# Rework of the kernel's opening: interleaved first two key-projection chunks with a half-piece start, and the semaphores and handovers around them

A Trainium2 kernel in raw Bass, reviewed for correctness before it was run.

## The reference

~~~python
import math
import jax, jax.numpy as jnp
from jax import lax
import numpy as np
D_MODEL = 2048
BATCH = 1
SEQ = 256
DEPTH = 2
MEM_LEN = 256
N_EVEN = (DEPTH + 1) // 2
N_ODD = DEPTH // 2
WIDTH_A = D_MODEL // 2
WIDTH_B = D_MODEL // 2
POOL_WINDOWS = (2, 4, 8, 16)
N_POOL_GROUPS = len(POOL_WINDOWS)
POOL_GROUP = WIDTH_A // N_POOL_GROUPS
HGRN_HEAD_DIM = 128
HGRN_HEADS = WIDTH_B // HGRN_HEAD_DIM
HGRN_CHUNK = 32
SB_HEAD_DIM = 128
SB_HEADS = D_MODEL // SB_HEAD_DIM
SB_BLOCK = 128
XA_HEADS = 4
XA_HEAD_DIM = D_MODEL // XA_HEADS
EVEN_IN = 2 * WIDTH_A + 4 * WIDTH_B
ODD_IN = 4 * D_MODEL
EPS = 1e-6
kernel_name = 'hybrid_pool_hgrn2_stickbreak_block'
def rms_norm(x, g):
    xf = x.astype(jnp.float32)
    y = xf * lax.rsqrt(jnp.mean(xf * xf, axis=-1, keepdims=True) + EPS)
    return (y * g.astype(jnp.float32)).astype(x.dtype)
def pool_mixer(u, w, scale):
    B, S, _ = u.shape
    ug = u.astype(jnp.float32).reshape(B, S, N_POOL_GROUPS, POOL_GROUP)
    cs = jnp.cumsum(ug, axis=1)
    pooled = []
    for gi, win in enumerate(POOL_WINDOWS):
        c = cs[:, :, gi]
        shifted = jnp.pad(c, ((0, 0), (win, 0), (0, 0)))[:, :S]
        cnt = jnp.minimum(jnp.arange(1, S + 1), win).astype(jnp.float32)
        pooled.append((c - shifted) / cnt[None, :, None])
    mixed = jnp.stack(pooled, axis=2) - ug
    y = jnp.einsum('bsgc,gcd->bsgd', mixed, w.astype(jnp.float32))
    y = y.reshape(B, S, WIDTH_A) * scale.astype(jnp.float32)
    return y.astype(u.dtype)
def hgrn2(q, f_logit, inp, lb, norm_g):
    B, S, _ = q.shape
    H, D, C = HGRN_HEADS, HGRN_HEAD_DIM, HGRN_CHUNK
    N = S // C
    f32 = jnp.float32
    f = lb + (1.0 - lb) * jax.nn.sigmoid(f_logit.astype(f32))
    logf = jnp.log(f)
    k = 1.0 - f
    def heads(t):
        return t.astype(f32).reshape(B, N, C, H, D).transpose(0, 3, 1, 2, 4)
    qh, kh, ih, lfh = heads(q), heads(k), heads(inp), heads(logf)
    bcum = jnp.cumsum(lfh, axis=3)
    q_t = qh * jnp.exp(bcum)
    k_t = kh * jnp.exp(-bcum)
    causal = jnp.tril(jnp.ones((C, C), dtype=bool))
    scores = jnp.where(causal, jnp.einsum('bhncd,bhnsd->bhncs', q_t, k_t), 0.0)
    o_intra = jnp.einsum('bhncs,bhnsv->bhncv', scores, ih)
    b_last = bcum[:, :, :, -1]
    k_end = kh * jnp.exp(b_last[:, :, :, None, :] - bcum)
    U = jnp.einsum('bhnsd,bhnsv->bhndv', k_end, ih)
    decay = jnp.exp(b_last)
    def step(state, xs):
        d, u = xs
        return d[..., None] * state + u, state
    s0 = jnp.zeros((B, H, D, D), f32)
    _, s_prev = lax.scan(step, s0, (decay.transpose(2, 0, 1, 3), U.transpose(2, 0, 1, 3, 4)))
    s_prev = s_prev.transpose(1, 2, 0, 3, 4)
    o = o_intra + jnp.einsum('bhncd,bhndv->bhncv', q_t, s_prev)
    o = o.transpose(0, 2, 3, 1, 4).reshape(B, S, H, D)
    o = o * lax.rsqrt(jnp.mean(o * o, axis=-1, keepdims=True) + EPS)
    o = o * norm_g.astype(f32).reshape(H, D)
    return o.reshape(B, S, WIDTH_B).astype(q.dtype)
def stick_breaking_attention(q, k, v):
    S = q.shape[2]
    scale = 1.0 / math.sqrt(SB_HEAD_DIM)
    outs = []
    for blk in range(S // SB_BLOCK):
        t0, t1 = blk * SB_BLOCK, (blk + 1) * SB_BLOCK
        qb, kb, vb = q[:, :, t0:t1], k[:, :, :t1], v[:, :, :t1]
        z = jnp.einsum('bhtd,bhsd->bhts', qb, kb).astype(jnp.float32) * scale
        mask = jnp.arange(t1)[None, :] < jnp.arange(t0, t1)[:, None]
        log_beta = jax.nn.log_sigmoid(z)
        log_keep = jnp.where(mask, jax.nn.log_sigmoid(-z), 0.0)
        rev = jnp.cumsum(log_keep[..., ::-1], axis=-1)[..., ::-1] - log_keep
        A = jnp.where(mask, jnp.exp(log_beta + rev), 0.0)
        outs.append(jnp.einsum('bhts,bhsd->bhtd', A.astype(vb.dtype), vb))
    return jnp.concatenate(outs, axis=2)
def cross_attention(h, m, wq, wkv, wo):
    B, S, _ = h.shape
    M = m.shape[1]
    q = (h @ wq).reshape(B, S, XA_HEADS, XA_HEAD_DIM)
    k, v = jnp.split(m @ wkv, 2, axis=-1)
    k = k.reshape(B, M, XA_HEADS, XA_HEAD_DIM)
    v = v.reshape(B, M, XA_HEADS, XA_HEAD_DIM)
    s = jnp.einsum('bshd,bmhd->bhsm', q, k).astype(jnp.float32) / math.sqrt(XA_HEAD_DIM)
    p = jax.nn.softmax(s, axis=-1).astype(v.dtype)
    o = jnp.einsum('bhsm,bmhd->bshd', p, v).reshape(B, S, D_MODEL)
    return o @ wo
def setup_inputs(seed: int = 0) -> dict:
    key = jax.random.key(seed)
    ks = jax.random.split(key, 20)
    f32 = jnp.float32
    nrm = lambda k, shape, s: jax.random.normal(k, shape, f32) * s
    return {
        'x': nrm(ks[0], (BATCH, SEQ, D_MODEL), 1.0),
        'mem': nrm(ks[1], (BATCH, MEM_LEN, D_MODEL), 1.0),
        'norm_mix_g': 1.0 + nrm(ks[2], (DEPTH, D_MODEL), 0.02),
        'norm_xa_g': 1.0 + nrm(ks[3], (DEPTH, D_MODEL), 0.02),
        'norm_mem_g': 1.0 + nrm(ks[4], (DEPTH, D_MODEL), 0.02),
        'final_norm_g': 1.0 + nrm(ks[5], (D_MODEL,), 0.02),
        'w_in_even': nrm(ks[6], (N_EVEN, D_MODEL, EVEN_IN), D_MODEL ** -0.5),
        'pool_w': nrm(ks[7], (N_EVEN, N_POOL_GROUPS, POOL_GROUP, POOL_GROUP), POOL_GROUP ** -0.5),
        'pool_scale': 1.0 + nrm(ks[8], (N_EVEN, WIDTH_A), 0.02),
        'hgrn_lower_bounds': nrm(ks[9], (N_EVEN + 1, WIDTH_B), 0.1),
        'hgrn_norm_g': 1.0 + nrm(ks[10], (N_EVEN, WIDTH_B), 0.02),
        'w_out_even': nrm(ks[11], (N_EVEN, WIDTH_A + WIDTH_B, D_MODEL), (WIDTH_A + WIDTH_B) ** -0.5),
        'w_in_odd': nrm(ks[12], (N_ODD, D_MODEL, ODD_IN), D_MODEL ** -0.5),
        'w_out_odd': nrm(ks[13], (N_ODD, D_MODEL, D_MODEL), D_MODEL ** -0.5),
        'xa_wq': nrm(ks[14], (DEPTH, D_MODEL, D_MODEL), D_MODEL ** -0.5),
        'xa_wkv': nrm(ks[15], (DEPTH, D_MODEL, 2 * D_MODEL), D_MODEL ** -0.5),
        'xa_wo': nrm(ks[16], (DEPTH, D_MODEL, D_MODEL), D_MODEL ** -0.5),
    }
def reference(x, mem, norm_mix_g, norm_xa_g, norm_mem_g, final_norm_g,
              w_in_even, pool_w, pool_scale, hgrn_lower_bounds, hgrn_norm_g, w_out_even,
              w_in_odd, w_out_odd, xa_wq, xa_wkv, xa_wo):
    B, S, _ = x.shape
    lb_table = jnp.cumsum(jax.nn.softmax(hgrn_lower_bounds.astype(jnp.float32), axis=0), axis=0)
    for l in range(DEPTH):
        h = rms_norm(x, norm_mix_g[l])
        if l % 2 == 0:
            e = l // 2
            u = h @ w_in_even[e]
            a_in, a_gate, b_q, b_f, b_i, b_gate = jnp.split(u, 6, axis=-1)
            y_a = pool_mixer(a_in, pool_w[e], pool_scale[e]) * jax.nn.silu(a_gate)
            y_b = hgrn2(b_q, b_f, b_i, lb_table[e], hgrn_norm_g[e]) * jax.nn.silu(b_gate)
            x = x + jnp.concatenate([y_a, y_b], axis=-1) @ w_out_even[e]
        else:
            o = l // 2
            u = h @ w_in_odd[o]
            q, k, v, gate = jnp.split(u, 4, axis=-1)
            sh = lambda t: t.reshape(B, S, SB_HEADS, SB_HEAD_DIM).transpose(0, 2, 1, 3)
            att = stick_breaking_attention(sh(q), sh(k), sh(v))
            att = att.transpose(0, 2, 1, 3).reshape(B, S, D_MODEL)
            x = x + (att * jax.nn.silu(gate)) @ w_out_odd[o]
        hx = rms_norm(x, norm_xa_g[l])
        hm = rms_norm(mem, norm_mem_g[l])
        x = x + cross_attention(hx, hm, xa_wq[l], xa_wkv[l], xa_wo[l])
    return rms_norm(x, final_norm_g)
_drawn_inputs = setup_inputs
def setup_inputs(seed=0):
    import zlib
    import numpy as np
    out = dict(_drawn_inputs(seed))
    spreads = {}
    factors = {'norm_xa_g': 8.0,
     'norm_mem_g': 8.0,
     'final_norm_g': 2.742,
     'pool_scale': 8.0,
     'hgrn_norm_g': 7.436}
    for name, (base, spread) in spreads.items():
        noise = np.random.default_rng([zlib.crc32(name.encode()), seed]).standard_normal(out[name].shape)
        drawn = base * np.exp(spread * noise) if base else spread * noise
        out[name] = __import__('jax').numpy.asarray(drawn.astype(out[name].dtype))
    for name, factor in factors.items():
        out[name] = (out[name] * factor).astype(out[name].dtype)
    return out
~~~

## The kernel before

This version passed the check below.

Parts that the change does not touch are left out, as marked.

~~~python
from contextlib import ExitStack
import concourse.bass as bass
from concourse import mybir
ALU = mybir.AluOpType
ACT = mybir.ActivationFunctionType
AX = mybir.AxisListType
F32 = mybir.dt.float32
F32R = mybir.dt.float32r
P = 128
D = 2048
S = 256
KT = D // P
CH = 256
NP = 4
KP = KT // NP
EPS = 1e-6
HC = 32
NHC = S // HC
HEAD = 128
XA_HEADS = 4
XA_SCALE = float(D // XA_HEADS) ** -0.5
SB_SCALE = float(HEAD) ** -0.5
WIDTH = D // 2
BIG = 3.0e38
WINDOWS = (2, 4, 8, 16)
PAD = 16
PARAMS = {}
# ... lines 28 to 30 left out
N_PARAMS = sum(n for _, n in PARAMS.values())
CONSTS = {}
# ... lines 33 to 35 left out
N_CONSTS = sum(n for _, n in CONSTS.values())
C_KV0, C_POOL, C_GATE, C_HGRN, C_OUT0, C_XQ0, C_OX0 = 0, 16, 20, 24, 40, 48, 56
C_KV1, C_SB, C_OUT1, C_XQ1, C_OX1, C_END = 64, 80, 112, 120, 128, 136
FINAL_BANK = {(0, 0): 4, (0, 1): 5, (1, 0): 0, (1, 1): 1, (0, 2): 6, (0, 3): 3, (1, 2): 2, (1, 3): 7}
FINAL_ORDER = {rq: n for n, rq in enumerate(FINAL_BANK)}
def build(nc, x, mem, params, consts, inv_count, pool_w, w_in_even, w_out_even, w_in_odd, w_out_odd,
          xa_wq, xa_wkv, xa_wo, out, stop=None):
    with ExitStack() as ctx:
        def sb(name, shape, dt=F32):
            return ctx.enter_context(nc.sbuf_tensor(name, shape, dt))
        def sem(name):
            return ctx.enter_context(nc.semaphore(name))
# ... lines 48 to 65 left out
        SCR = 8192
        scratch = sb("scratch", [P, SCR])
        ps = ctx.enter_context(nc.psum_tensor("ps", [P, 8, 512], F32))
        def prm(name, a=0, n=None):
            o, m = PARAMS[name]
            return par[:, o + a:o + a + (n or m)]
# ... lines 72 to 103 left out
        hg_st = view(6144, 2, NHC - 1, P)
        out_xg = view(7168, 2, S)
        xq_q, xq_e = view(0, 4, S), view(1024, 2, S)
        sb_q, sb_k, sb_v, sb_sg = view(0, 2, S), view(512, 2, S), view(1024, 2, S), view(1536, 2, S)
        sb_l, sb_sp, sb_a = view(2048, 2, 3 * P), view(2816, 2, 3 * P), view(3584, 2, 3 * P)
        sb_rc, sb_at = view(4352, 2, 3 * P), view(5120, 2, 3 * P)
        par_in, const_in, x_in, pool_in, out_done = (sem(n) for n in ("par_in", "const_in", "x_in", "pool_in", "out_done"))
        mem_in = [sem(f"mem_in{p}") for p in range(NP)]
        raw_in = [sem(f"raw_in{p}") for p in range(NP)]
        hi_ready = sem("hi_ready")
        lo_ready = sem("lo_ready")
        piece_done = sem("piece_done")
        evac_done = sem("evac_done")
        xpair_ready = sem("xpair_ready")
        ypair_ready = sem("ypair_ready")
        names = """in_sq in_added in_hi first_hi zero_ready tile_done tile_x xt_done eps_ready acc_ready acc_zero stats_done rs_raw rs_root rs_ready mem_keys
            lb_a lb_b lb_c lb_d lb_ready prod_ready cs_ready diff_ready diff_scaled mixed_ready pool_g pool_sig_ready pool_gs pool_mm pool_y
            y_hi hg_logit hg_sig hg_f0 hg_f1 hg_logf hg_bcum hg_exps hg_d hg_kexp hg_keys hg_ktr hg_kcopy hg_values
            hg_u hg_state hg_query hg_scores hg_scores_m hg_omm hg_osq hg_otr hg_r0 hg_r1 hg_gate hg_gsig hg_gg0 hg_gg1 hg_y0 hg_y1
            x_half x_sq xg_ready xg_hi
            xa_q xa_qhi xa_qlo xa_khi xa_klo xa_vhi xa_vlo xa_ptlo xa_scores xa_max xa_exp xa_rs xa_p xa_ptr xa_pt xa_pv xa_hi
            sb_qr sb_kr sb_z sb_abs sb_exp sb_ln sb_sp0 sb_sp1 sb_cum sb_log sb_tr sb_at sb_aexp sb_am sb_vr sb_av sb_gate sb_gsig sb_gg sb_y
            fin_tr cs_zero""".split()
        s = {n: sem(n) for n in names}
        fin_out = [[sem(f"fin_out{half}{r}") for r in range(2)] for half in range(2)]
        block = ctx.enter_context(nc.Block())
        def wview(w):
            return w.rearrange("(k p) n -> p k n", p=P)
        W_ine, W_oute, W_ino, W_outo = (wview(w[0]) for w in (w_in_even, w_out_even, w_in_odd, w_out_odd))
        W_q, W_kv, W_o = ([wview(w[l]) for l in range(2)] for w in (xa_wq, xa_wkv, xa_wo))
        @block.sync
        def _(sp):
            def load_chunk(c, w, col):
                for p in range(NP):
                    sp.wait_ge(lo_ready, c * 4 + (p + 1))
                    sp.dma_start(raw[:, p], w[:, KP * p:KP * (p + 1), bass.ds(col, CH)]).then_inc(raw_in[p], 16)
            def plain(c0, w, n_chunks, first=0):
                with sp.Fori(first, n_chunks // 2, 1) as it:
                    for j in range(2):
                        load_chunk(it * 2 + (c0 + j), w, it * (2 * CH) + j * CH)
            def wide(c0, w):
                for e in range(4):
                    for half in range(2):
                        for p in range(NP):
                            c, k = c0 + 8 + 2 * e + half, 8 * half + 2 * p
                            sp.wait_ge(lo_ready, c * 4 + (p + 1))
                            sp.dma_start(raw[:, p].rearrange("p (a b) n -> p a (b n)", a=2),
                                         w[:, k:k + 2, D + e * 2 * CH:D + (e + 1) * 2 * CH]).then_inc(raw_in[p], 16)
            def load_memory(p):
                sp.dma_start(xkT[:, KP * p:KP * (p + 1), :], mem[:, KP * p:KP * (p + 1), :]).then_inc(mem_in[p], 16)
            def load_piece(c, p, w, col):
                sp.wait_ge(lo_ready, c * 4 + (p + 1))
                sp.dma_start(raw[:, p], w[:, KP * p:KP * (p + 1), col:col + CH]).then_inc(raw_in[p], 16)
            for p in range(NP):
                load_memory(p)
                load_piece(0, p, W_kv[0], 0)
            for p in range(NP):
                load_piece(1, p, W_kv[0], 1 * CH)
                if p == 1:
                    sp.dma_start(cst[:], consts).then_inc(const_in, 16)
            for p in range(NP):
                load_piece(2, p, W_kv[0], 2 * CH)
                sp.dma_start(xT[:, KP * p:KP * (p + 1), :], x[:, KP * p:KP * (p + 1), :]).then_inc(x_in, 16)
            for p in range(NP):
                load_piece(3, p, W_kv[0], 3 * CH)
            plain(C_KV0, W_kv[0], 8, first=2)
            wide(C_KV0, W_kv[0])
            sp.wait_ge(s["acc_ready"], 2)
            sp.dma_start(pool_inv, inv_count).then_inc(pool_in, 16)
            sp.dma_start(pool_wt, pool_w[0].rearrange("g (t p) d -> p (g t) d", p=P)).then_inc(pool_in, 16)
            plain(C_POOL, W_ine, 8)
            with sp.Fori(0, 4, 1) as it:
                for j, base in enumerate((3, 4, 2, 5)):
                    load_chunk(it * 4 + (C_HGRN + j), W_ine, it * CH + base * WIDTH)
            plain(C_OUT0, W_oute, 8)
            plain(C_XQ0, W_q[0], 8)
            plain(C_OX0, W_o[0], 8)
            sp.wait_ge(s["xa_scores"], XA_HEADS)
            for p in range(NP):
                load_memory(p)
# ... lines 184 to 191 left out
            for half in range(2):
                for r in range(2):
                    cols = slice(half * D // 2, (half + 1) * D // 2)
                    sp.wait_ge(fin_out[half][r], 2)
                    sp.dma_start(out[0, r * P:(r + 1) * P, cols], xv[:, r, cols]).then_inc(out_done, 16)
            sp.wait_ge(out_done, 64)
        @block.tensor
        def _(pe):
            mm, tr = nc.tensor.matmul, nc.tensor.transpose
            def piece(c, parity, p, operand, mode, ready=None, evacuated=1):
                if p == 0:
                    pe.wait_ge(evac_done, c + evacuated)
                pe.wait_ge(lo_ready, c * 4 + (p + 5))
                if ready is not None:
                    pe.wait_ge(ready[0], ready[1] + 2 * (p + 1))
                still, move = (wpair, operand) if mode == "T" else (operand, wpair)
                for k in range(KP * p, KP * (p + 1)):
# ... lines 209 to 211 left out
                    for j in range(2):
                        last = mm(ps[:, 2 * parity + j, S:2 * S], still[:, k, 1, j * P:(j + 1) * P], move[:, k, 0],
                                  start=False, stop=(k == KT - 1))
                last.then_inc(piece_done, 1)
            def chunk(c, parity, operand, mode, ready=None, hooks=(), evacuated=1):
                for p in range(NP):
                    piece(c, parity, p, operand, mode, ready, evacuated)
                    for at, work in hooks:
                        if at == p:
                            work()
            def stats(n, columns=False):
                pe.wait_ge(s["acc_ready"], n)
                if n > 1:
                    pe.wait_ge(s["rs_raw"], n - 1)
                bank = ps[:, 7, :]
                last = mm(bank[:, 0:S], ones, acc[:, 0, :], start=True, stop=not columns, skip_group_check=True)
# ... lines 228 to 285 left out
            def attend_hooks(base, h, at):
                n = h + (base + 1)
                def scores():
                    pe.wait_ge(s["xa_klo"], n)
                    pe.wait_ge(ypair_ready, h * 2 + (40 if base else 16))
                    for half in range(2):
                        pe.wait_ge(s["xa_qlo"], n * 2 + (half - 1))
                        for r in range(2):
                            for k in range(2 * half, 2 * half + 2):
# ... lines 295 to 314 left out
                                          start=(m == 0 and v_part == p_part), stop=(m == v_part == 1),
                                          skip_group_check=True)
                        if b % 2:
                            last.then_inc(s["xa_pv"], 1)
                return ((at, scores), (at + 1, turn), (at + 2, mix_values))
            def xq_stage(c0, base, x_ready, n_stats):
                chunk(c0, 0, xpair, "T", x_ready, hooks=((3, lambda: stats(n_stats)),))
                chunk(c0 + 1, 1, xpair, "T")
                with pe.Fori(1, XA_HEADS, 1) as it:
                    attend(base, it - 1, it * 2 + c0, xpair, None, at=1)
                    chunk(it * 2 + (c0 + 1), 1, xpair, "T")
            pe.nop().then_inc(piece_done, 4)
            pe.wait_ge(s["zero_ready"], 1)
            for n in range(9):
                mm(ps[:, 7, 0:S], sq[:, 0, 0:P], sq[:, 1, :], start=True, stop=True, skip_group_check=True)
            chunk(0, 0, ypair, "T", (ypair_ready, 0))
            chunk(1, 1, ypair, "T", hooks=((1, lambda: (
                pe.wait_ge(const_in, 16),
                stats(1, columns=True))),))
            kv(C_KV0, first=1)
            for c in range(C_POOL, C_GATE):
                if c == C_POOL:
                    chunk(c, 0, xpair, "T", (xpair_ready, 0), ((3, lambda: stats(2, columns=True)),), evacuated=0)
                else:
                    chunk(c, c % 2, xpair, "T")
            def pool_product(g):
                def work():
                    pe.wait_ge(pool_in, 32)
                    pe.wait_ge(s["mixed_ready"], g + 1)
                    if g >= 2:
                        pe.wait_ge(s["pool_y"], 2 * (g - 1))
                    for b in range(2):
                        for t in range(2):
                            last = mm(ps[:, 4 + g % 2, b * S:(b + 1) * S], pool_wt[:, g, t, b * P:(b + 1) * P],
                                      pool_u[:, 2 * g + t, :], start=(t == 0), stop=(t == 1), skip_group_check=True)
# ... lines 350 to 449 left out
            def column_sums(part, start, stop):
# ... lines 451 to 453 left out
                return last
            pe.wait_ge(s["acc_ready"], 6)
            column_sums(acc[:, 0, :], True, False)
            pe.wait_ge(s["xg_ready"], 24 + 6)
# ... lines 458 to 461 left out
            pe.wait_ge(s["x_sq"], 24 + 9)
            column_sums(sq[:, 1, :], False, True).then_inc(s["stats_done"], 1)
            pe.wait_ge(evac_done, C_END + 1)
            transpose_block(1, 0)
            transpose_block(1, 1)
            transpose_block(0, 2)
            pe.wait_ge(s["tile_x"], 2)
            pe.wait_ge(s["xg_ready"], 24 + 8)
            transpose_block(0, 3)
            transpose_block(1, 2)
            pe.wait_ge(s["rs_raw"], 6)
            transpose_block(1, 3)
        @block.scalar
        def _(act):
            fn = nc.scalar.activation
            def split_hi(c, p, later=0):
                act.wait_ge(raw_in[p], c * 16 + 16)
                act.wait_ge(piece_done, c * 4 + (p + 1 + later))
                fn(wpair[:, KP * p:KP * (p + 1), 0, :], raw[:, p], ACT.Copy).then_inc(hi_ready, 1)
            def slot(c, steps=(), convert=True, swapped=False):
                for p in range(NP):
                    if convert:
                        split_hi(c + 1, p, 1 if swapped and p == NP - 1 else 0)
                    for at, work in steps:
                        if at == p:
                            work()
            def rs_root(n, dst=rs, width=S + 2):
                act.wait_ge(s["rs_raw"], n)
                fn(dst[:, 0:width], dst[:, 0:width], ACT.Sqrt).then_inc(s["rs_root"], 1)
            def squares(src, p):
                fn(in_sq[:, p, :], src[:, KP * p:KP * (p + 1), :].rearrange("p k n -> p (k n)"),
                   ACT.Square).then_inc(s["in_sq"], 1)
            def features_hi(dst, src, gain, p, n=KP):
                for k in range(KP * p, KP * p + n):
                    last = fn(dst[:, k, 0, :], src[:, k, :], ACT.Copy, scale=prm(gain, k, 1))
                last.then_inc(s["in_hi"], 1)
            def out_stage(c0, heads=None, pair=True, steps=(), after=None):
                def hi(it, j):
                    def work():
                        act.wait_ge(s["xg_ready"], n_xg + it * 2 + (j + 1))
                        k = it * 4 + 2 * j
                        fn(xpair[:, bass.ds(k, 2), 0, :], out_xg, ACT.Copy).then_inc(s["xg_hi"], 1)
                    return work
                n_xg = xg_count[0]
                xg_count[0] += 8
                if heads is not None:
                    steps = attend(heads, XA_HEADS - 1, at=0)
                slot(c0, steps + (((3, hi(0, 0)),) if pair else ()), swapped=bool(steps))
                slot(c0 + 1, ((3, hi(0, 1)),) if pair else ())
                with act.Fori(1, 4 if after is None else 3, 1) as it:
                    for j in range(2):
# ... lines 513 to 517 left out
            def attend(base, h, at):
# ... lines 519 to 525 left out
                def values_hi():
                    act.wait_ge(s["xa_pv"], (n - 1) * 2)
                    fn(xq_v[:, :, 0], xv[:, :, bass.ds(h * 512, 512)], ACT.Copy).then_inc(s["xa_vhi"], 1)
                def copy_pt():
                    act.wait_ge(s["xa_ptr"], n)
                    fn(xq_pt[:, :, 0], ps[:, 5, :].rearrange("p (a b) -> p a b", a=2), ACT.Copy).then_inc(s["xa_pt"], 1)
                def hi():
                    for b in range(2):
                        act.wait_ge(s["xa_pv"], n * 2 + (b - 1))
                        fn(ypair[:, bass.ds(h * 4 + 2 * b, 2), 0, :],
                           ps[:, 6 + b, :].rearrange("p (a b) -> p a b", a=2), ACT.Copy).then_inc(s["xa_hi"], 1)
                return ((at, exps), (at, values_hi), (at + 1, copy_pt), (at + 2, hi))
            def keys_hi(base, h):
                def work():
                    act.wait_ge(s["xa_scores"], h + base)
                    fn(ypair[:, bass.ds(h * 4, 4), 0, :], xkT[:, bass.ds(h * 4, 4), :], ACT.Copy).then_inc(s["xa_khi"], 1)
                return work
            def xq_stage(c0, base, n_stats):
                slot(c0, ((3, lambda: rs_root(n_stats, width=S)),))
                slot(c0 + 1, ((2, keys_hi(base, 0)),))
                with act.Fori(1, XA_HEADS, 1) as it:
                    slot(it * 2 + c0, attend(base, it - 1, at=1))
                    slot(it * 2 + (c0 + 1), ((2, keys_hi(base, it)),))
            act.dma_start(par[:], params).then_inc(par_in, 16)
            act.wait_ge(s["eps_ready"], 1)
            fn(xa_sum[:, 0:1], eps, ACT.Copy)
            act.wait_ge(par_in, 16)
            for p in range(NP):
                act.wait_ge(mem_in[p], 16)
                features_hi(ypair, xkT, "mem0", p, KP // 2 if p == 0 else KP)
                split_hi(0, p)
            slot(0, tuple((p, lambda p=p: squares(xkT, p)) for p in range(NP)))
            def bounds():
                act.wait_ge(s["lb_a"], 2)
                fn(lb_t0, lb_t0, ACT.Exp)
                fn(lb_t1, lb_t1, ACT.Exp).then_inc(s["lb_b"], 1)
            def x_hi(p):
                def work():
                    act.wait_ge(x_in, 64)
                    features_hi(xpair, xT, "mix0", p)
                return work
            def x_squares(p):
                def work():
                    act.wait_ge(s["acc_ready"], 1)
                    squares(xT, p)
                return work
            slot(1, ((0, lambda: rs_root(1, mrs)),))
            slot(2)
            slot(3, tuple((p, x_hi(p)) for p in range(NP)))
            slot(4, tuple((p, x_squares(p)) for p in range(NP)))
            slot(5)
            with act.Fori(3, C_POOL // 2, 1) as it:
                for j in range(2):
                    slot(it * 2 + j)
            bounds()
            for c in range(C_POOL, C_GATE):
                slot(c, ((3, lambda: rs_root(2)),) if c == C_POOL else ())
            for g in range(4):
                def gate_sigmoid():
                    act.wait_ge(s["pool_g"], g + 1)
                    fn(pool_sig, tmp[:, g % 2], ACT.Sigmoid).then_inc(s["pool_sig_ready"], 1)
                    act.wait_ge(s["pool_y"], 2 * (g + 1))
                    fn(ypair[:, 2 * g:2 * g + 2, 0, :], tmp[:, g % 2], ACT.Copy).then_inc(s["y_hi"], 1)
                slot(C_GATE + g, ((3, gate_sigmoid),))
            def hgrn(it, pipelined):
# ... lines 591 to 597 left out
                def exps():
                    act.wait_ge(s["hg_bcum"], it + 1)
                    fn(hg_eb, hg_b, ACT.Exp)
                    fn(hg_kt, hg_b, ACT.Exp, scale=-1.0).then_inc(s["hg_exps"], 1)
                def key_exp():
                    act.wait_ge(s["hg_d"], it + 1)
                    fn(hg_ke, hg_ke, ACT.Exp).then_inc(s["hg_kexp"], 1)
                def key_copy():
                    act.wait_ge(s["hg_ktr"], it + 1)
                    fn(hg_ken.rearrange("p a b -> p (a b)"), ps[:, 4, :], ACT.Copy).then_inc(s["hg_kcopy"], 1)
                def gate():
                    act.wait_ge(s["hg_gate"], it + 1)
# ... lines 610 to 615 left out
            def hgrn_tail(it, at, turn_at):
                def output_squares():
# ... lines 618 to 622 left out
                    act.wait_ge(s["hg_osq"], it + 1)
                    fn(hg_rs, hg_ss, ACT.Ln, scale=1.0 / HEAD, bias=eps).then_inc(s["hg_r0"], 1)
                    act.wait_ge(s["hg_r0"], it + 1)
                    fn(hg_rs, hg_rs, ACT.Exp, scale=-0.5).then_inc(s["hg_r1"], 1)
                def output_hi():
                    act.wait_ge(s["hg_y1"], it + 1)
                    fn(ypair[:, bass.ds(it * 2 + 8, 2), 0, :], hg_o, ACT.Copy).then_inc(s["y_hi"], 1)
                return ((at, output_squares), (turn_at, output_hi))
            hgrn(0, False)
# ... lines 632 to 647 left out
            with act.Fori(0, 8, 1) as it:
# ... lines 649 to 663 left out
                def turned():
                    for h in range(2):
                        act.wait_ge(s["sb_tr"], it * 2 + (h + 1))
                        fn(sb_at[:, h, :], ps[:, 4 + h, 0:3 * P], ACT.Copy).then_inc(s["sb_at"], 1)
                def gate():
                    act.wait_ge(s["sb_gate"], it + 1)
                    fn(sb_sg, tmp[:, 1], ACT.Sigmoid).then_inc(s["sb_gsig"], 1)
                    act.wait_ge(s["sb_y"], it + 1)
                    fn(ypair[:, bass.ds(it * 2, 2), 0, :], tmp[:, 1], ACT.Copy).then_inc(s["y_hi"], 1)
                c = it * 4 + C_SB
                slot(c)
# ... lines 675 to 679 left out
            def last_squares():
                act.wait_ge(s["xt_done"], 24 + 7)
                for j in range(2):
                    act.wait_ge(s["tile_x"], j + 1)
                    fn(sq[:, j, :], xT[:, KT - 2 + j, :], ACT.Square).then_inc(s["x_sq"], 1)
            out_stage(C_OX1, heads=XA_HEADS, pair=False, after=((3, last_squares),))
            act.wait_ge(s["rs_raw"], 6)
            fn(rs_col, rs_col, ACT.Sqrt).then_inc(s["rs_root"], 1)
            act.wait_ge(s["rs_ready"], 6)
            for half in range(2):
                for r in range(2):
                    q = 2 * half
                    act.wait_ge(s["fin_tr"], FINAL_ORDER[r, q] + 1)
                    fn(xv[:, r, q * 512:(q + 1) * 512], ps[:, FINAL_BANK[r, q], :], ACT.Copy,
                       scale=rs_col[:, r:r + 1]).then_inc(fin_out[half][r], 1)
        @block.vector
        def _(dve):
            v = nc.vector
            END = "end"
            def split_lo(c, p):
                dve.wait_ge(hi_ready, c * 4 + (p + 1))
                kp = slice(KP * p, KP * (p + 1))
                v.tensor_tensor(wpair[:, kp, 1, :], raw[:, p], wpair[:, kp, 0, :].bitcast(F32),
                                ALU.subtract).then_inc(lo_ready, 1)
            def slot(c, steps=(), convert=True):
                for p in range(NP):
# ... lines 706 to 710 left out
                    for at, work in steps:
                        if at == p:
                            work()
            def take(c, parity, dst):
                dve.wait_ge(piece_done, c * 4 + 8)
                v.tensor_reduce(dst, ps[:, 2 * parity:2 * parity + 2, :].rearrange("p j (h n) -> p j n h", h=2),
                                AX.X, ALU.add).then_inc(evac_done, 1)
                dve.wait_ge(evac_done, c + 3)
            def rs_step(n, dst=rs, columns=True):
                dve.wait_ge(s["stats_done"], n)
                width = S + 2 if columns else S
                v.tensor_scalar(dst[:, 0:width], ps[:, 7, 0:width], 1.0 / D, EPS, ALU.mult, ALU.add).then_inc(s["rs_raw"], 1)
                dve.wait_ge(s["rs_root"], n)
                v.reciprocal(dst[:, 0:width], dst[:, 0:width]).then_inc(s["rs_ready"], 1)
                dve.wait_ge(s["rs_ready"], n)
            def features_lo(dst, src, gain, p, hi0, done):
                dve.wait_ge(s["in_hi"], hi0 + p + 1)
                for k in range(KP * p, KP * (p + 1)):
                    last = v.scalar_tensor_tensor(dst[:, k, 1, :], src[:, k, :], prm(gain, k, 1),
                                                  dst[:, k, 0, :].bitcast(F32), ALU.mult, ALU.subtract)
                last.then_inc(done, 2)
            def add_squares(n, p):
                dve.wait_ge(s["in_sq"], n * NP + p + 1)
                v.tensor_tensor(in_sq[:, 0, :], in_sq[:, 0, :], in_sq[:, p, :], ALU.add).then_inc(s["in_added"], 1)
                dve.wait_ge(s["in_added"], n * NP + p)
            def fold_squares(n):
                v.tensor_tensor(in_sq[:, 0, 0:2 * S], in_sq[:, 0, 0:2 * S], in_sq[:, 0, 2 * S:4 * S],
                                ALU.add).then_inc(s["in_added"], 1)
                dve.wait_ge(s["in_added"], n * NP + NP)
                v.tensor_tensor(acc[:, 0, :], in_sq[:, 0, 0:S], in_sq[:, 0, S:2 * S], ALU.add).then_inc(s["acc_ready"], 1)
            def keys(c0, it, j):
                def work():
                    take(it * 2 + (c0 + j), j, tmp[:, j])
                    v.tensor_tensor(xkT[:, bass.ds(it * 4 + 2 * j, 2), :], tmp[:, j], mrs_row2, ALU.mult).then_inc(s["mem_keys"], 1)
                return work
            def kv(c0, first):
                with dve.Fori(first, 4, 1) as it:
                    for j in range(2):
                        slot(it * 2 + (c0 + j), ((END, keys(c0, it, j)),))
                for e in range(4):
                    c = c0 + 8 + 2 * e
                    def values(e=e, c=c):
                        dve.wait_ge(piece_done, (c + 1) * 4 + 8)
                        for r in range(2):
                            v.tensor_scalar(xv[:, r, e * 2 * CH:(e + 1) * 2 * CH], ps[:, 2 * (e % 2) + r, :],
                                            mrs[:, S + r:S + r + 1], None, ALU.mult).then_inc(evac_done, 1)
                    slot(c)
                    slot(c + 1, ((END, values),))
            def attend(base, h, at):
# ... lines 760 to 770 left out
                def lo():
                    for b in range(2):
                        dve.wait_ge(s["xa_hi"], n * 2 + (b - 1))
                        v.tensor_tensor(ypair[:, bass.ds(h * 4 + 2 * b, 2), 1, :],
                                        ps[:, 6 + b, :].rearrange("p (a b) -> p a b", a=2),
                                        ypair[:, bass.ds(h * 4 + 2 * b, 2), 0, :].bitcast(F32),
                                        ALU.subtract).then_inc(ypair_ready, 1)
                def values_lo():
                    dve.wait_ge(s["xa_vhi"], n)
                    v.tensor_tensor(xq_v[:, :, 1], xv[:, :, bass.ds(h * 512, 512)], xq_v[:, :, 0].bitcast(F32),
                                    ALU.subtract).then_inc(s["xa_vlo"], 1)
                def turned_lo():
                    dve.wait_ge(s["xa_pt"], n)
                    v.tensor_tensor(xq_pt[:, :, 1], ps[:, 5, :].rearrange("p (a b) -> p a b", a=2),
                                    xq_pt[:, :, 0].bitcast(F32), ALU.subtract).then_inc(s["xa_ptlo"], 1)
                return ((at, softmax), (at, values_lo), (at + 1, turned_lo), (at + 2, lo))
            def xq_stage(c0, base, n_stats):
                def query(it, j):
                    def work():
                        take(it * 2 + (c0 + j), j, tmp[:, j])
                        v.scalar_tensor_tensor(xq_q[:, 2 * j:2 * j + 2, :], tmp[:, j], XA_SCALE, rs_row2,
# ... lines 792 to 795 left out
                def split_query(it, j):
                    def work():
                        n = (it + base) * 2 + (j + 1)
                        pair = xq_qp[:, 2 * j:2 * j + 2]
# ... lines 800 to 803 left out
                        v.tensor_tensor(pair[:, :, 1, :], xq_q[:, 2 * j:2 * j + 2, :], pair[:, :, 0, :].bitcast(F32),
                                        ALU.subtract).then_inc(s["xa_qlo"], 1)
                    return work
                slot(c0, ((3, lambda: rs_step(n_stats, columns=False)), (3, query(0, 0))))
# ... lines 808 to 811 left out
            def keys_lo(base, h):
                def work():
                    dve.wait_ge(s["xa_khi"], h + (base + 1))
                    v.tensor_tensor(ypair[:, bass.ds(h * 4, 4), 1, :], xkT[:, bass.ds(h * 4, 4), :],
                                    ypair[:, bass.ds(h * 4, 4), 0, :].bitcast(F32), ALU.subtract).then_inc(s["xa_klo"], 1)
                return work
            out_count = [0]
            def out_stage(c0, heads=None, pair=True, steps=(), after=None):
                n0 = out_count[0]
                out_count[0] += 8
                def residual(it, j, later=0):
                    def add_product():
                        c = it * 2 + (c0 + j)
                        blk = bass.ds(it * 4 + 2 * j, 2)
                        both = ps[:, 2 * j:2 * j + 2, :].rearrange("p j (h n) -> p j h n", h=2)
                        dve.wait_ge(piece_done, c * 4 + (8 + later))
                        v.tensor_tensor(xT[:, blk, :], both[:, :, 0], xT[:, blk, :], ALU.add).then_inc(s["x_half"], 1)
                        dve.wait_ge(s["x_half"], n0 + it * 2 + (j + 1))
                        v.tensor_tensor(xT[:, blk, :], both[:, :, 1], xT[:, blk, :], ALU.add).then_inc(evac_done, 1)
                    def lo():
                        dve.wait_ge(s["xg_hi"], n0 + it * 2 + (j + 1))
                        v.tensor_tensor(xpair[:, bass.ds(it * 4 + 2 * j, 2), 1, :], out_xg,
                                        xpair[:, bass.ds(it * 4 + 2 * j, 2), 0, :].bitcast(F32),
                                        ALU.subtract).then_inc(xpair_ready, 1)
                    return ((END, add_product),) + (((3, lo),) if pair else ())
                if heads is not None:
                    steps = attend(heads, XA_HEADS - 1, at=0)
                slot(c0, steps + residual(0, 0, later=1 if steps else 0))
                slot(c0 + 1, residual(0, 1))
                with dve.Fori(1, 4 if after is None else 3, 1) as it:
                    for j in range(2):
                        slot(it * 2 + (c0 + j), residual(it, j))
                if after is not None:
                    slot(c0 + 6, residual(3, 0))
                    slot(c0 + 7, after + (residual(3, 1) if pair else ()), convert=c0 + 8 < C_END)
            v.memset(eps, EPS).then_inc(s["eps_ready"], 1)
            v.memset(sq[:], 0.0).then_inc(s["zero_ready"], 1)
            v.nop().then_inc(lo_ready, 4)
            v.nop().then_inc(evac_done, 2)
            dve.wait_ge(par_in, 16)
            dve.wait_ge(mem_in[0], 16)
            for k in range(KP // 2, KP):
                last = v.tensor_scalar(ypair[:, k, 0, :], xkT[:, k, :], prm("mem0", k, 1), None, ALU.mult)
            last.then_inc(s["first_hi"], 1)
            dve.wait_ge(s["first_hi"], 1)
            for k in (2, 3, 0, 1):
                if k == 0:
                    dve.wait_ge(s["in_hi"], 1)
                last = v.scalar_tensor_tensor(ypair[:, k, 1, :], xkT[:, k, :], prm("mem0", k, 1),
                                              ypair[:, k, 0, :].bitcast(F32), ALU.mult, ALU.subtract)
            last.then_inc(ypair_ready, 2)
            split_lo(0, 0)
            for p in range(1, NP):
                features_lo(ypair, xkT, "mem0", p, 0, ypair_ready)
                split_lo(0, p)
            def x_lo(p):
                return lambda: features_lo(xpair, xT, "mix0", p, 4, xpair_ready)
            def sums(n):
                return tuple((p, lambda p=p: add_squares(n, p)) for p in range(1, NP)) + ((3, lambda: fold_squares(n)),)
            slot(0, sums(0))
            slot(1, ((0, lambda: rs_step(1, mrs)), (0, keys(0, 0, 0)), (END, keys(0, 0, 1))))
            slot(2, ((END, keys(0, 1, 0)),))
            slot(3, tuple((p, x_lo(p)) for p in range(NP)) + ((END, keys(0, 1, 1)),))
            slot(4, sums(1) + ((END, keys(0, 2, 0)),))
            slot(5, ((END, keys(0, 2, 1)),))
            v.tensor_tensor(lb, prm("bound0"), prm("bound1"), ALU.max).then_inc(s["lb_a"], 1)
            dve.wait_ge(s["lb_a"], 1)
            v.tensor_tensor(lb_t0, prm("bound0"), lb, ALU.subtract)
            v.tensor_tensor(lb_t1, prm("bound1"), lb, ALU.subtract).then_inc(s["lb_a"], 1)
            kv(C_KV0, first=3)
            dve.wait_ge(s["lb_b"], 1)
            v.tensor_tensor(lb_t1, lb_t0, lb_t1, ALU.add).then_inc(s["lb_c"], 1)
            dve.wait_ge(s["lb_c"], 1)
            v.reciprocal(lb_t1, lb_t1).then_inc(s["lb_c"], 1)
            dve.wait_ge(s["lb_c"], 2)
            v.tensor_tensor(lb, lb_t0, lb_t1, ALU.mult).then_inc(s["lb_d"], 1)
            dve.wait_ge(s["lb_d"], 1)
            v.tensor_scalar(oml, lb, -1.0, 1.0, ALU.mult, ALU.add).then_inc(s["lb_ready"], 1)
            for c in range(C_POOL, C_GATE):
                def pool_input():
# ... lines 892 to 905 left out
            for g in range(4):
# ... lines 907 to 910 left out
                def pool_output():
# ... lines 912 to 921 left out
                    v.tensor_tensor(ypair[:, 2 * g:2 * g + 2, 1, :], t, ypair[:, 2 * g:2 * g + 2, 0, :].bitcast(F32),
                                    ALU.subtract).then_inc(ypair_ready, 1)
                slot(C_GATE + g, ((END, pool_gate), (3, pool_output)))
            def hgrn(it, pipelined):
# ... lines 926 to 931 left out
                def forget():
                    dve.wait_ge(s["hg_sig"], it + 1)
                    v.tensor_tensor(hg_k, hg_k, bc(oml[:, bass.ds(it * 2, 2)]), ALU.mult).then_inc(s["hg_f0"], 1)
                    dve.wait_ge(s["hg_f0"], it + 1)
                    v.tensor_tensor(hg_k, hg_k, bc(lb[:, bass.ds(it * 2, 2)]), ALU.add).then_inc(s["hg_f1"], 1)
                def cumulate():
                    dve.wait_ge(s["hg_logf"], it + 1)
# ... lines 939 to 1164 left out
def kernel(**inputs):
# ... lines 1166 to 1188 left out
    handles = [nc.dram_tensor(n, v.shape, F32, kind="ExternalInput").ap() for n, v in arrays.items()]
    out = nc.dram_tensor("out", (1, S, D), F32, kind="ExternalOutput").ap()
# ... lines 1191 to 1194 left out
~~~

## The change

The opening of the kernel waits for memory features and weights, so the first two weight chunks are now worked together, piece by piece. Each arriving quarter of the memory serves both chunks, and their sums stay open in banks 0–1 and 2–3. The very first piece is loaded, split and multiplied in two halves so that the tensor engine starts sooner. The sums of squares, the statistics and the first key scaling move later to fit the new order, and feature readiness is signalled every two rows instead of every four.

~~~diff
--- before.py
+++ after.py
@@ -115,9 +115,9 @@
         piece_done = sem("piece_done")
         evac_done = sem("evac_done")
         xpair_ready = sem("xpair_ready")
         ypair_ready = sem("ypair_ready")
-        names = """in_sq in_added in_hi first_hi zero_ready tile_done tile_x xt_done eps_ready acc_ready acc_zero stats_done rs_raw rs_root rs_ready mem_keys
+        names = """mem_half raw_half hi_half lo_half in_sq in_added in_hi first_hi zero_ready tile_done tile_x xt_done eps_ready acc_ready acc_zero stats_done rs_raw rs_root rs_ready mem_keys
             lb_a lb_b lb_c lb_d lb_ready prod_ready cs_ready diff_ready diff_scaled mixed_ready pool_g pool_sig_ready pool_gs pool_mm pool_y
             y_hi hg_logit hg_sig hg_f0 hg_f1 hg_logf hg_bcum hg_exps hg_d hg_kexp hg_keys hg_ktr hg_kcopy hg_values
             hg_u hg_state hg_query hg_scores hg_scores_m hg_omm hg_osq hg_otr hg_r0 hg_r1 hg_gate hg_gsig hg_gg0 hg_gg1 hg_y0 hg_y1
             x_half x_sq xg_ready xg_hi
@@ -153,15 +153,21 @@
                 sp.dma_start(xkT[:, KP * p:KP * (p + 1), :], mem[:, KP * p:KP * (p + 1), :]).then_inc(mem_in[p], 16)
             def load_piece(c, p, w, col):
                 sp.wait_ge(lo_ready, c * 4 + (p + 1))
                 sp.dma_start(raw[:, p], w[:, KP * p:KP * (p + 1), col:col + CH]).then_inc(raw_in[p], 16)
-            for p in range(NP):
-                load_memory(p)
-                load_piece(0, p, W_kv[0], 0)
-            for p in range(NP):
-                load_piece(1, p, W_kv[0], 1 * CH)
-                if p == 1:
-                    sp.dma_start(cst[:], consts).then_inc(const_in, 16)
+            def load_first(i):
+                q, j = i // 2, i % 2
+                sp.wait_ge(lo_ready, i + 1)
+                sp.dma_start(raw[:, i % NP], W_kv[0][:, KP * q:KP * (q + 1), j * CH:(j + 1) * CH]).then_inc(raw_in[i % NP], 16)
+            for k, mem_sem, raw_sem in ((0, s["mem_half"], s["raw_half"]), (KP // 2, mem_in[0], raw_in[0])):
+                sp.dma_start(xkT[:, k:k + KP // 2, :], mem[:, k:k + KP // 2, :]).then_inc(mem_sem, 16)
+                sp.dma_start(raw[:, 0, k:k + KP // 2, :], W_kv[0][:, k:k + KP // 2, 0:CH]).then_inc(raw_sem, 16)
+            load_first(1)
+            for q in range(1, NP):
+                load_memory(q)
+                load_first(2 * q)
+                load_first(2 * q + 1)
+            sp.dma_start(cst[:], consts).then_inc(const_in, 16)
             for p in range(NP):
                 load_piece(2, p, W_kv[0], 2 * CH)
                 sp.dma_start(xT[:, KP * p:KP * (p + 1), :], x[:, KP * p:KP * (p + 1), :]).then_inc(x_in, 16)
             for p in range(NP):
@@ -326,13 +332,30 @@
             pe.nop().then_inc(piece_done, 4)
             pe.wait_ge(s["zero_ready"], 1)
             for n in range(9):
                 mm(ps[:, 7, 0:S], sq[:, 0, 0:P], sq[:, 1, :], start=True, stop=True, skip_group_check=True)
-            chunk(0, 0, ypair, "T", (ypair_ready, 0))
-            chunk(1, 1, ypair, "T", hooks=((1, lambda: (
+            for i in range(2 * NP):
+                q, j, w = i // 2, i % 2, KP * (i % NP)
+                if i == 0:
+                    pe.wait_ge(s["lo_half"], 1)
+                    pe.wait_ge(ypair_ready, 1)
+                for kk in range(KP):
+                    k = KP * q + kk
+                    if kk == (KP // 2 if i == 0 else 0):
+                        pe.wait_ge(lo_ready, i + 5)
+                        pe.wait_ge(ypair_ready, 2 * (q + 1))
+                    for t in range(2):
+                        mm(ps[:, 2 * j + t, :], wpair[:, w + kk, 0, t * P:(t + 1) * P],
+                           ypair[:, k].rearrange("p h n -> p (h n)"), start=(k == 0), stop=False)
+                    for t in range(2):
+                        last = mm(ps[:, 2 * j + t, S:2 * S], wpair[:, w + kk, 1, t * P:(t + 1) * P], ypair[:, k, 0],
+                                  start=False, stop=(k == KT - 1))
+                last.then_inc(piece_done, 1)
+            chunk(2, 0, ypair, "T", hooks=((1, lambda: (
                 pe.wait_ge(const_in, 16),
                 stats(1, columns=True))),))
-            kv(C_KV0, first=1)
+            chunk(3, 1, ypair, "T")
+            kv(C_KV0, first=2)
             for c in range(C_POOL, C_GATE):
                 if c == C_POOL:
                     chunk(c, 0, xpair, "T", (xpair_ready, 0), ((3, lambda: stats(2, columns=True)),), evacuated=0)
                 else:
@@ -490,12 +513,13 @@
                 fn(dst[:, 0:width], dst[:, 0:width], ACT.Sqrt).then_inc(s["rs_root"], 1)
             def squares(src, p):
                 fn(in_sq[:, p, :], src[:, KP * p:KP * (p + 1), :].rearrange("p k n -> p (k n)"),
                    ACT.Square).then_inc(s["in_sq"], 1)
-            def features_hi(dst, src, gain, p, n=KP):
-                for k in range(KP * p, KP * p + n):
+            def features_hi(dst, src, gain, p):
+                for k in range(KP * p, KP * p + KP):
                     last = fn(dst[:, k, 0, :], src[:, k, :], ACT.Copy, scale=prm(gain, k, 1))
-                last.then_inc(s["in_hi"], 1)
+                    if k % 2:
+                        last.then_inc(s["in_hi"], 1)
             def out_stage(c0, heads=None, pair=True, steps=(), after=None):
                 def hi(it, j):
                     def work():
                         act.wait_ge(s["xg_ready"], n_xg + it * 2 + (j + 1))
@@ -549,13 +573,22 @@
             act.dma_start(par[:], params).then_inc(par_in, 16)
             act.wait_ge(s["eps_ready"], 1)
             fn(xa_sum[:, 0:1], eps, ACT.Copy)
             act.wait_ge(par_in, 16)
-            for p in range(NP):
-                act.wait_ge(mem_in[p], 16)
-                features_hi(ypair, xkT, "mem0", p, KP // 2 if p == 0 else KP)
-                split_hi(0, p)
-            slot(0, tuple((p, lambda p=p: squares(xkT, p)) for p in range(NP)))
+            for k, mem_sem, raw_sem in ((0, s["mem_half"], s["raw_half"]), (KP // 2, mem_in[0], raw_in[0])):
+                act.wait_ge(mem_sem, 16)
+                fn(ypair[:, k, 0, :], xkT[:, k, :], ACT.Copy, scale=prm("mem0", k, 1)).then_inc(s["in_hi"], 1)
+                act.wait_ge(raw_sem, 16)
+                half = fn(wpair[:, k:k + KP // 2, 0, :], raw[:, 0, k:k + KP // 2, :], ACT.Copy)
+                half.then_inc(hi_ready if k else s["hi_half"], 1)
+            split_hi(0, 1)
+            for q in range(1, NP):
+                act.wait_ge(mem_in[q], 16)
+                features_hi(ypair, xkT, "mem0", q)
+                split_hi(q // 2, 2 * q % NP)
+                split_hi(q // 2, 2 * q % NP + 1)
+                squares(xkT, q - 1)
+            squares(xkT, NP - 1)
             def bounds():
                 act.wait_ge(s["lb_a"], 2)
                 fn(lb_t0, lb_t0, ACT.Exp)
                 fn(lb_t1, lb_t1, ACT.Exp).then_inc(s["lb_b"], 1)
@@ -568,10 +601,10 @@
                 def work():
                     act.wait_ge(s["acc_ready"], 1)
                     squares(xT, p)
                 return work
-            slot(1, ((0, lambda: rs_root(1, mrs)),))
-            slot(2)
+            slot(1)
+            slot(2, ((1, lambda: rs_root(1, mrs)),))
             slot(3, tuple((p, x_hi(p)) for p in range(NP)))
             slot(4, tuple((p, x_squares(p)) for p in range(NP)))
             slot(5)
             with act.Fori(3, C_POOL // 2, 1) as it:
@@ -723,10 +756,11 @@
                 dve.wait_ge(s["rs_root"], n)
                 v.reciprocal(dst[:, 0:width], dst[:, 0:width]).then_inc(s["rs_ready"], 1)
                 dve.wait_ge(s["rs_ready"], n)
             def features_lo(dst, src, gain, p, hi0, done):
-                dve.wait_ge(s["in_hi"], hi0 + p + 1)
                 for k in range(KP * p, KP * (p + 1)):
+                    if k % 2 == 0:
+                        dve.wait_ge(s["in_hi"], 2 * hi0 + k // 2 + 1)
                     last = v.scalar_tensor_tensor(dst[:, k, 1, :], src[:, k, :], prm(gain, k, 1),
                                                   dst[:, k, 0, :].bitcast(F32), ALU.mult, ALU.subtract)
                 last.then_inc(done, 2)
             def add_squares(n, p):
@@ -848,30 +882,47 @@
             v.memset(sq[:], 0.0).then_inc(s["zero_ready"], 1)
             v.nop().then_inc(lo_ready, 4)
             v.nop().then_inc(evac_done, 2)
             dve.wait_ge(par_in, 16)
-            dve.wait_ge(mem_in[0], 16)
-            for k in range(KP // 2, KP):
-                last = v.tensor_scalar(ypair[:, k, 0, :], xkT[:, k, :], prm("mem0", k, 1), None, ALU.mult)
-            last.then_inc(s["first_hi"], 1)
-            dve.wait_ge(s["first_hi"], 1)
-            for k in (2, 3, 0, 1):
-                if k == 0:
-                    dve.wait_ge(s["in_hi"], 1)
-                last = v.scalar_tensor_tensor(ypair[:, k, 1, :], xkT[:, k, :], prm("mem0", k, 1),
-                                              ypair[:, k, 0, :].bitcast(F32), ALU.mult, ALU.subtract)
-            last.then_inc(ypair_ready, 2)
-            split_lo(0, 0)
-            for p in range(1, NP):
-                features_lo(ypair, xkT, "mem0", p, 0, ypair_ready)
-                split_lo(0, p)
+            for n, (k, mem_sem) in enumerate(((0, s["mem_half"]), (KP // 2, mem_in[0]))):
+                dve.wait_ge(mem_sem, 16)
+                v.tensor_scalar(ypair[:, k + 1, 0, :], xkT[:, k + 1, :], prm("mem0", k + 1, 1), None,
+                                ALU.mult).then_inc(s["first_hi"], 1)
+                dve.wait_ge(s["in_hi"], n + 1)
+                dve.wait_ge(s["first_hi"], n + 1)
+                for m in (k, k + 1):
+                    last = v.scalar_tensor_tensor(ypair[:, m, 1, :], xkT[:, m, :], prm("mem0", m, 1),
+                                                  ypair[:, m, 0, :].bitcast(F32), ALU.mult, ALU.subtract)
+                last.then_inc(ypair_ready, 1)
+                dve.wait_ge(hi_ready if n else s["hi_half"], 1)
+                half = v.tensor_tensor(wpair[:, k:k + KP // 2, 1, :], raw[:, 0, k:k + KP // 2, :],
+                                       wpair[:, k:k + KP // 2, 0, :].bitcast(F32), ALU.subtract)
+                half.then_inc(lo_ready if n else s["lo_half"], 1)
+            split_lo(0, 1)
+            for q in range(1, NP):
+                features_lo(ypair, xkT, "mem0", q, 0, ypair_ready)
+                split_lo(q // 2, 2 * q % NP)
+                split_lo(q // 2, 2 * q % NP + 1)
             def x_lo(p):
                 return lambda: features_lo(xpair, xT, "mix0", p, 4, xpair_ready)
             def sums(n):
                 return tuple((p, lambda p=p: add_squares(n, p)) for p in range(1, NP)) + ((3, lambda: fold_squares(n)),)
-            slot(0, sums(0))
-            slot(1, ((0, lambda: rs_step(1, mrs)), (0, keys(0, 0, 0)), (END, keys(0, 0, 1))))
-            slot(2, ((END, keys(0, 1, 0)),))
+            def first_take(j):
+                dve.wait_ge(piece_done, 11 + j)
+                v.tensor_reduce(tmp[:, j], ps[:, 2 * j:2 * j + 2, :].rearrange("p j (h n) -> p j n h", h=2),
+                                AX.X, ALU.add).then_inc(evac_done, 1)
+            def first_keys(j):
+                v.tensor_tensor(xkT[:, 2 * j:2 * j + 2, :], tmp[:, j], mrs_row2, ALU.mult).then_inc(s["mem_keys"], 1)
+            split_lo(2, 0)
+            for _, work in sums(0):
+                work()
+            split_lo(2, 1)
+            first_take(0)
+            split_lo(2, 2)
+            first_take(1)
+            split_lo(2, 3)
+            dve.wait_ge(evac_done, 4)
+            slot(2, ((1, lambda: rs_step(1, mrs)), (1, lambda: first_keys(0)), (2, lambda: first_keys(1)), (END, keys(0, 1, 0))))
             slot(3, tuple((p, x_lo(p)) for p in range(NP)) + ((END, keys(0, 1, 1)),))
             slot(4, sums(1) + ((END, keys(0, 2, 0)),))
             slot(5, ((END, keys(0, 2, 1)),))
             v.tensor_tensor(lb, prm("bound0"), prm("bound1"), ALU.max).then_inc(s["lb_a"], 1)
~~~

## The check

The check is the build for the chip, then a run in the instruction-level simulator with its race detector on. The run must end, and the outputs must be finite and agree with the reference within bounds. The ways it can end:

A. it passes
B. a data race: two accesses to the same memory (SBUF, PSUM or DRAM) that nothing orders, a PSUM bank conflict among them
C. a semaphore race: a wait that different increments can meet, or an increment or clear that is not ordered with a wait and can change what the wait sees
D. deadlock or hang: instructions wait on each other for ever, whether the build finds the cycle, the simulator stops, or the run times out
E. NaN or inf turns up in an output or on the way
F. wrong values: finite, but they differ from the reference by more than the check allows
G. a read of memory that was never written or still holds another tile's data, or an access out of bounds
H. the build refuses the kernel: no space, an operand or instruction that the hardware rules do not allow, or a check of the builder such as low-precision accumulation
I. the chip stops the program with an error

## The review, before the run

The new order numbers eight items `i`, with `q, j = i // 2, i % 2`. Item `i` uses slot `i % NP` of `raw` and `wpair`. The main risk is that later code still counts in chunks of four, so the counts come first.

**lo_ready.** The nop gives 4. Item 0 adds one, on its second half only; the first half goes to `lo_half`. Items 1 to 7 follow through `split_lo(q // 2, 2 * q % NP)` and its neighbour, so the value is 5+i after item i. The tensor engine waits for `i + 5`. The load of item i waits for `i + 1`, which is the release of the same raw slot by item i-4. After item 7 the value is 12, and `split_lo(2, 0)` makes it 13, as `piece(2, 0)` wants.

**hi_ready and piece_done.** `hi_ready` is i+1 after item i, which matches `c * 4 + (p + 1)`. `piece_done` is 5+i. `split_hi(1, 0)` waits for 5, so item 0 has released wpair slot 0. `split_hi(2, p)` waits for 9+p, which is item 4+p.

**raw_in and mem_in.** The first halves use `raw_half` and `mem_half`, so `raw_in[0]` and `mem_in[0]` still receive 16 once. Item 4 brings `raw_in[0]` to 32, which is what `split_hi(1, 0)` needs. The second memory load still finds 16 on `mem_in[0]`.

**in_hi.** This shared helper deserves the least trust. `features_hi` now increments twice per call, and `features_lo` waits for `2 * hi0 + k // 2 + 1`. The opening gives 2 for q=0 and 6 for q=1..3, total 8. `x_lo` passes hi0=4 and so starts from 8. Any other paired caller scales alike. A direct wait on `in_hi` in the omitted lines would break, but every wait shown goes through the helper or the new opening.

**ypair_ready.** It rises 1+1+2+2+2 = 8, as before, so the later offsets hold. The tensor engine waits for 1 before rows 0–1 and 2 before rows 2–3. Each increment follows waits on `in_hi` and `first_hi`, so the rows written by ScalarE and by VectorE are both covered. The half-piece weight goes ScalarE, `hi_half`, VectorE, `lo_half`, PE.

**PSUM.** Two groups are open together, but in separate banks: `2 * j + t` gives 0,1 and 2,3. Each starts only at `k == 0` and fills all 512 columns. Per the Trainium skill's PSUM page, a starting matmul clears flags only in its own bank, so neither group damages the other. Item 6 leaves `piece_done` at 11 and item 7 at 12, matching `11 + j` in `first_take`. `evac_done` goes 2, 3, 4, and chunks 2 and 3 wait for 3 and 4. `take(2)` then waits for 5. Omitting the evacuation wait for the first two chunks is safe because banks 0–3 are fresh.

**tmp and xkT.** `first_take` has no wait of its own, but `dve.wait_ge(evac_done, 4)` stands before the `first_keys` reads. `first_keys` overwrites `xkT` only after `rs_step(1, mrs)`. That depends on `stats_done`, hence on `acc_ready` and all four `in_sq` increments, so the ScalarE readers are finished. Rows 0–1 and 2–3 match `it * 4 + 2 * j`.

**Deadlock.** PE runs the statistics after piece (2,1). VectorE finishes `sums(0)` before `split_lo(2, 1)`, so `acc_ready` is already set, and the constants are queued before chunk 2's loads. `rs_root(1, mrs)` comes after `split_hi(3, 1)`, which on the tensor engine needs only piece (2,1). VectorE enters `rs_step` after `split_lo(3, 1)`. No cycle remains. PE's `kv(C_KV0, first=2)` continues at chunk 4.

**Rest.** Weight slices, `wpair[:, w + kk]` against `ypair[:, k]`, the hi/lo products and the order over k agree with the visible old form. The dtypes are those used before. About 131 semaphores are declared, below the 256 on the core, of which some are reserved.

Chances: A 93%, B 2%, C 1%, D 1%, E 0.5%, F 1%, G 0.5%, H 0.8%, I 0.2%.

Forecast: A.

## The result

The version failed with a data race.

~~~text
RaceCondition: Single-core race (core 0)
WRITE(tmp) without proper synchronization with prior op READ(tmp) which is DVE instruction #45, but this WRITE is only synchronized with DVE instructions through #44.
Prior Instruction I-8782 : DVE TensorTensor wait:S[rs_ready]>=1 out=[dt.float32@xkT_set:[[4096, 128], [1, 512]]] in=[dt.float32@tmp_set:[[1024, 128], [1, 512]], dt.float32@mrs_set:[[258, 128], [0, 2], [1, 256]]] op=AluOpType.mult  update:S[mem_keys]++1
Current Instruction I-8787 : DVE TensorReduce wait:S[piece_done]>=16 out=[dt.float32@tmp_set:[[1024, 128], [1, 512]]] in=[dt.float32@ps_set:[[4096, 128], [512, 2], [1, 256], [256, 2]]] op=AluOpType.add axis=AxisListType.X  update:S[evac_done]++1
~~~

## The repair

A later version passed the same check. Against the failing version:

~~~diff
--- before.py
+++ after.py
@@ -915,19 +915,20 @@
             split_lo(2, 0)
             for _, work in sums(0):
                 work()
             split_lo(2, 1)
             first_take(0)
             split_lo(2, 2)
             first_take(1)
             split_lo(2, 3)
             dve.wait_ge(evac_done, 4)
-            slot(2, ((1, lambda: rs_step(1, mrs)), (1, lambda: first_keys(0)), (2, lambda: first_keys(1)), (END, keys(0, 1, 0))))
+            slot(2, ((1, lambda: rs_step(1, mrs)), (1, lambda: first_keys(0)), (2, lambda: first_keys(1)),
+                     (END, lambda: dve.wait_ge(s["mem_keys"], 2)), (END, keys(0, 1, 0))))
             slot(3, tuple((p, x_lo(p)) for p in range(NP)) + ((END, keys(0, 1, 1)),))
             slot(4, sums(1) + ((END, keys(0, 2, 0)),))
             slot(5, ((END, keys(0, 2, 1)),))
             v.tensor_tensor(lb, prm("bound0"), prm("bound1"), ALU.max).then_inc(s["lb_a"], 1)
             dve.wait_ge(s["lb_a"], 1)
             v.tensor_tensor(lb_t0, prm("bound0"), lb, ALU.subtract)
             v.tensor_tensor(lb_t1, prm("bound1"), lb, ALU.subtract).then_inc(s["lb_a"], 1)
             kv(C_KV0, first=3)
             dve.wait_ge(s["lb_b"], 1)
~~~

## Why

**The fault.** `tmp[:, 0]` is refilled by chunk 2 with no wait before the refill that leads back to the last reader of its old contents.

The two instructions in the message can be identified from the code.

- The prior read, I-8782, is a TensorTensor that waits `rs_ready>=1` and multiplies `tmp` by `mrs` into `xkT`. It is the multiply in `first_keys(0)`. Its wait is the last line of `rs_step(1, mrs)`.
- The current write, I-8787, is a TensorReduce that waits `piece_done>=16`. In `take`, `c * 4 + 8` is 16 for c = 2, so it is the reduce in `keys(0, 1, 0)`, which writes `tmp[:, 0]`.

**What VectorE has waited for by then.** The detector does not count queue order alone on VectorE as synchronisation. It wants a semaphore wait that leads back to the earlier instruction, or an explicit drain. These are the waits that bear on the pair:

- `rs_ready>=1` covers VectorE up to the `reciprocal` in `rs_step`, the instruction just before the multiply. That is the "through #44". Counting the code from one gives reciprocal 44 and multiply 45, provided the two nops are not counted and the left-out body of `slot` issues one `split_lo` per piece.
- `piece_done>=16` is raised by the tensor engine after piece 3 of chunk 2. That piece needed `lo_ready` of 2·4+3+5 = 16, which comes from `split_lo(2, 3)`, ahead of `rs_step`.
- `hi_ready` waits in later `split_lo` calls lead back to ScalarE, and from there, through `raw_in`, `piece_done` or `rs_raw`, no further than the first instruction of `rs_step`, again before the multiply.
- `dve.wait_ge(evac_done, 4)` stands before the multiplies, so for `tmp` it orders the `first_take` writes before the `first_keys` reads and does not reach the refill.
- The `dve.wait_ge(evac_done, c + 3)` inside `take` follows the reduce, which is too late for the reduce itself.

The multiply raises `mem_keys`, but none of the waits listed here uses it.

**Why the old order passed.** `keys(0, 0, 0)` read `tmp[:, 0]`. Then `keys(0, 0, 1)` ran a whole `take`, ending in a wait for its own reduce, `evac_done>=4`. That reduce is later in VectorE order than the multiply, so the wait covered the read before `keys(0, 1, 0)` wrote the buffer again. The change runs both reduces first and both multiplies afterwards. The self-wait that used to fall between read and refill now falls before the read.

The other half is not exposed in the same way. `tmp[:, 1]` is next written by `keys(0, 1, 1)`. Before that, `keys(0, 1, 0)` waits for `evac_done>=5`, which comes from a reduce issued after `first_keys(1)`.

**The repair.** One added step does the work: `(END, lambda: dve.wait_ge(s["mem_keys"], 2))`, placed ahead of `(END, keys(0, 1, 0))`. `first_keys(0)` and `first_keys(1)` raise `mem_keys` to 1 and 2, and nothing earlier in the shown VectorE code raises it. At 2 both reads are finished, so the refill is ordered after them. The rest of the diff only wraps the line. The repaired version passed, so both multiplies do precede the END steps; otherwise the wait could never be met.

This is a real ordering added to the program, not a change that hides the access from the checker. A wait for 1 would cover the reported pair by the same argument (not run).

**Not settled.** The left-out lines of `slot` hide where END steps fall relative to the last `split_lo`. The reported pair does not depend on that. One report is shown for the failing run, but the repair changes nothing else and passed.

## On a chip

Probably only the checker objects, though no page settles it: this is a write after a read on one strict first-in-first-out engine, with at least `split_lo(3, 2)` and `first_keys(1)` between the two. The Trainium skill's VectorE page measured stale data for a same-engine read after write between consecutive operations, and reports that one intervening operation removed it; it gives no measurement for a write after a read.

## The review in hindsight

The review went to the right buffer and stopped halfway. Its step was: "`first_take` has no wait of its own, but `dve.wait_ge(evac_done, 4)` stands before the `first_keys` reads." That closes write then read. The next write of `tmp[:, 0]`, by `keys(0, 1, 0)` in the same `slot(2, ...)` line, was never set against the `first_keys(0)` read. The same paragraph did ask the overwrite question for `xkT`, but only about readers on ScalarE.

The review also noted "`take(2)` then waits for 5" without observing that this wait follows the reduce in `take` and so cannot protect the reduce's own destination.

The code gave the clue. VectorE repeatedly waits on semaphores that it raises itself, as in `dve.wait_ge(s["rs_ready"], n)` and `dve.wait_ge(evac_done, c + 3)`, which suggests that queue order was not being relied upon. Listing every access to `tmp[:, 0]` with the wait between each pair gives reduce, `evac_done>=4`, multiply, then reduce again with `piece_done>=16`, which leads back no further than `split_lo(2, 3)`, and the `hi_ready` waits of `split_lo`, which lead back no further than `rs_step`. The counts of the other semaphores were worked out correctly, and the run contradicts none of them.

## What to carry to other kernels

When a helper that writes a buffer, waits and reads it is split so that several writes go first and the reads later, check both directions again: write before read, and read before the next write. A self-wait inside such a helper may also have been protecting the other half of a double buffer, and moving it ahead of the reads removes that cover. For each refill of a buffer last read by a compute instruction, trace its waits back to that reader's own increment or to one raised by a later compute instruction of the same in-order engine, as in the old version here, or find an explicit drain of that engine that the refill is ordered behind. This simulator's race detector asked for that here although both instructions run on VectorE.
